# A change to a kernel

A Trainium2 kernel in raw Bass. Each change is traced through the code before it is run; then its result is given, and at the end why.

## The inputs

From the reference program:

~~~python
D_MODEL = 1024
BATCH = 1
SEQ = 512
DEPTH = 1
HEAD_DIM = 64
ROPE_THETA = 10000.0
NORM_EPS = 1e-6
NEG_INF = -1e30
DIFF_HEADS = 4
DIFF_V_DIM = 2 * HEAD_DIM
DIFF_WIDTH = DIFF_HEADS * DIFF_V_DIM
Q_BLOCK = 128
NSA_HEADS = 8
NSA_KV_GROUPS = 2
NSA_HEADS_PER_GROUP = NSA_HEADS // NSA_KV_GROUPS
NSA_WIDTH = NSA_HEADS * HEAD_DIM
KV_COLS = NSA_KV_GROUPS * HEAD_DIM
CMP_BLOCK = 32
CMP_STRIDE = 16
CMP_HIDDEN = 4 * HEAD_DIM
SLC_BLOCK = 64
SLC_TOPK = 16
WINDOW = 512
NSA_Q_BLOCK = 64
N_BRANCHES = 3
MIX_WIDTH = DIFF_WIDTH + NSA_WIDTH
IN_COLS = 2 * DIFF_HEADS * 2 * HEAD_DIM + DIFF_WIDTH + NSA_WIDTH + 6 * KV_COLS + NSA_HEADS * N_BRANCHES
D_FF = ((8 * D_MODEL + 3 * 256 - 1) // (3 * 256)) * 256
DEPTH_2 = 2
N_EVEN = (DEPTH_2 + 1) // 2
N_ODD = DEPTH_2 // 2
D_CONV_A = D_MODEL // 2
N_FOX_HEADS = (D_MODEL // 2) // HEAD_DIM
D_FOX = N_FOX_HEADS * HEAD_DIM
SHORT_CONV_WIDTH = 3
CONFORMER_CONV_WIDTH = 31
BLOCK_Q = 128
_FF_RAW = -(-8 * D_MODEL // 3)
OFF_GB = 0
def setup_inputs(seed=0):
    out = dict(first_inputs(seed))
    for name, value in second_inputs(seed + 1).items():
        if name != "x":
            out[name + "_2"] = value
    return out
def setup_inputs(seed=0):
    import zlib
    import numpy as np
    out = dict(_drawn_inputs(seed))
    spreads = {}
    factors = {'lambda_q2': 8.0,
     'k_cmp_pos': 8.0,
     'b_pw1_2': 5.798,
     'b_dw_2': 3.237,
     'ln_b_2': 6.635,
     'b_pw2_2': 3.814}
    for name, (base, spread) in spreads.items():
        noise = np.random.default_rng([zlib.crc32(name.encode()), seed]).standard_normal(out[name].shape)
        drawn = base * np.exp(spread * noise) if base else spread * noise
        out[name] = jnp.asarray(drawn.astype(out[name].dtype))
    for name, factor in factors.items():
        out[name] = (out[name] * factor).astype(out[name].dtype)
    return out
~~~

## The kernel

This version passes the check below. Parts that the changes do not touch are left out, as marked.

~~~python
import math
from contextlib import ExitStack, contextmanager
import numpy as np
import concourse.bass as bass
from concourse import mybir
P = 128
S = 512
D = 1024
KC = D // P
NB = S // P
HD = 64
F = 2816
# ... lines 13 to 18 left out
LAM_INIT = 0.8 - 0.6 * math.exp(-0.3 * 0)
# ... lines 20 to 27 stand in the diff
A_BANKS = [("kc", 0), ("vc", 1), ("vg_0", 2), ("vg_1", 3), ("vg_2", 5), ("vg_3", 4), ("nq0", 1), ("nq1", 0), ("hidden", 4), ("nq2", 2),
           ("nq3", 3), ("ks", 5), ("kw", 1), ("turned", 0), ("dv_0", 2), ("dv_1", 3), ("dv_2", 4), ("dv_3", 5), ("w2", 0)] \
    + [(name, j % 2) for j, name in enumerate(A_WOVEN)]
A_BANK = dict(A_BANKS)
ROPES = ["kc", "nq0", "nq1", "nq2", "nq3", "ks", "kw"] + A_WOVEN
TOKEN_MAJOR = [f"{v}_{b}" for v in ("vg", "dv") for b in range(4)]
VG = 2 * P + 24
CMP = 32
WOVEN = [f"{w}{c}" for c in range(1, 4) for w in ("gc", "xa", "gb")]
# ... lines 37 to 55 left out
def a_done(name):
    return A_STREAM.index(name) + 1
# ... lines 58 to 75 left out
class Count:
# ... lines 77 to 85 left out
    def loop(self, engine, times, **per):
        start = dict(self.base)
        with engine.Fori(0, times) as i:
            self.reg, self.per = i, per
            yield i
# ... lines 91 to 99 left out
A_ROUNDS = nsa_rounds(0) + nsa_rounds(1) + diff_rounds(0) + nsa_rounds(2) + diff_rounds(1) + nsa_rounds(3)[:3] + diff_rounds(2) \
    + nsa_rounds(3)[3:] + diff_rounds(3)
MIX_BANK = {("nsa", 0): 6, ("nsa", 1): 7, ("diff", 0): 6, ("nsa", 2): 7, ("diff", 1): 6, ("nsa", 3): 7, ("diff", 2): 6, ("diff", 3): 6}
SET_BEGINS = {key: min(r for r, steps in enumerate(A_ROUNDS) if steps[0][:2] == key) for key in MIX_BANK}
SET_ENDS = sorted((max(r for r, steps in enumerate(A_ROUNDS) if steps[0][:2] == key),) + key for key in MIX_BANK)
# ... lines 105 to 111 stand in the diff
    return sum(step[-1] + 1 for step in steps) * P
def steps_upto(rounds, r):
    return sum(map(len, rounds[:r]))
def round_col(r):
    kind, head, b, i = A_ROUNDS[r][0]
    if kind == "diff":
        return 16 * 4 + 8 * head + 2 * i
    return 16 * head + 2 * steps_upto(nsa_rounds(head), nsa_rounds(head).index(A_ROUNDS[r]))
def step_col(r, k):
    return round_col(r) + (2 * k if A_ROUNDS[r][0][0] == "nsa" else 2 * (A_ROUNDS[r][k][3] - A_ROUNDS[r][0][3]))
def combined_by_dve(r):
    return A_ROUNDS[r][0][0] == "diff" and A_ROUNDS[r][0][3] == NB - 1
# ... lines 124 to 126 left out
def copies_by_dve(upto):
    return sum(steps[0][0] == "nsa" for steps in A_ROUNDS[:upto])
FOX_ROUNDS = [r for c in (0, 2) for r in ([(c, 3)], [(c, 0), (c, 2)], [(c + 1, 3)], [(c + 1, 0), (c + 1, 2)], [(c, 1), (c + 1, 1)])]
FOX_ENDS = (4, 9)
WEAVE = [(3, 7)] * 4 + [(5,)] * 5
WOVEN_ROUNDS = [[sum(map(len, WEAVE[:j])) + k for k in range(len(WEAVE[j]))] for j in range(len(WOVEN))]
def woven_bank(first, j):
    return (first + j % 2) % 4
# ... lines 135 to 140 stand in the diff
FINAL_BY_DVE = (0, 3, 6, 9, 12, 15)
def of_half(k):
    return slice((k // KC) * H, (k // KC + 1) * H)
def two_blocks(nc, xt, cols_in, tabs_in, angles_in, w8, w11, decay_rows, out):
    ctx = ExitStack()
    with ctx:
# ... lines 147 to 228 left out
        row_sum_b = sb("row_sum_b", [P, 32], F32, region)
        inv_sum_b = sb("inv_sum_b", [P, 32], F32, region)
# ... lines 231 to 254 left out
        unit_done, column_added, row_spread, pivot_added, ln_columns, mean_spread = (
            sem(s) for s in ("unit_done", "column_added", "row_spread", "pivot_added", "ln_columns", "mean_spread"))
# ... lines 257 to 266 left out
        fox_maxed, fox_coef, fox_copied_dve = (sem(s) for s in ("fox_maxed", "fox_coef", "fox_copied_dve"))
        fox_exped, fox_copied_act, fox_weighed, fox_values = (
            sem(s) for s in ("fox_exped", "fox_copied_act", "fox_weighed", "fox_values"))
# ... lines 270 to 315 left out
        def _(sp):
# ... lines 317 to 319 left out
            def load(tiles, source, i, j):
# ... lines 321 to 324 left out
                sp.dma_start(raw[:, slot, 0:tiles * P], source[i]).then_inc(weights_landed[slot], 16)
# ... lines 326 to 352 left out
        def _(pool):
            n = Count()
            def split(tiles, j):
                slot, w = j % SLOTS, tiles * P
                pool.wait_ge(weights_landed[j % RAW], n.take(f"landed_{j % RAW}", 16))
                if n.base.get("units", 0) >= SLOTS:
                    pool.wait_ge(unit_done, n.now("units", 1 - SLOTS))
# ... lines 360 to 362 left out
                pool.wait_ge(high_split, n.take("units"))
# ... lines 364 to 389 left out
            def weigh_pairs(rounds):
                for r in rounds:
# ... lines 392 to 404 left out
                    if steps[0][0] == "diff":
                        pool.wait_ge(second_weighed, n.now("second_weighed"))
                        w = width(steps)
                        ins = nc.gpsimd.tensor_tensor(e_ring[:, 0, r % 4, 0:w], e_ring[:, 0, r % 4, 0:w], e_ring[:, 1, r % 4, 0:w], ALU.add)
                    ins.then_inc(weighed, 1)
            def weigh_fox(rounds):
                for r in rounds:
                    if r >= len(FOX_ROUNDS):
                        continue
                    steps = FOX_ROUNDS[r]
                    pool.wait_ge(fox_coef, r + 1)
                    for k, (step, off) in enumerate(zip(steps, places(steps))):
                        part, c, w = slice(off, off + (step[1] + 1) * P), 2 * (steps_upto(FOX_ROUNDS, r) + k), (step[1] + 1) * P
                        ins = nc.gpsimd.tensor_tensor(e_fox[:, :, r % 4, part], e_fox[:, :, r % 4, part],
                                                      inv_sum_b[:, c:c + 2].unsqueeze(2).to_broadcast([P, 2, w]), ALU.mult)
                    ins.then_inc(fox_weighed, 1)
            ends, u = [], 0
            for tiles, count in SEGMENTS:
                cuts = [(at + TOGETHER, add_norm) for at in NORMS_AT[:-1] if u < at + TOGETHER <= u + count]
                if u == 0:
                    first = A_UNITS - len(A_WOVEN) + SLOTS
                    after = [list(r) for r in A_WOVEN_ROUNDS[1:]] + [list(range(A_LEFT, len(A_ROUNDS)))]
                    cuts[0:0] = [(first, lambda: weigh_pairs(A_WOVEN_ROUNDS[0]))] \
                        + [(first + j + 1, lambda rounds=rounds: weigh_pairs(rounds)) for j, rounds in enumerate(after)]
                if u == NORMS_AT[1]:
                    first = u + len(B_ORDER) - len(WOVEN) + SLOTS
                    cuts[1:1] = [(first + j, lambda rounds=rounds: weigh_fox(rounds)) for j, rounds in enumerate(WOVEN_ROUNDS)]
# ... lines 432 to 435 left out
                for at, action in cuts:
                    ends.append((tiles, at, action))
                if (cuts or [(None, None)])[-1][0] != u + count:
                    ends.append((tiles, u + count, None))
                u += count
            for tiles, end, action in ends:
                count = end - n.base.get("units", 0)
                peel = SLOTS if n.base.get("units", 0) == 0 else 0
                for j in range(peel):
                    if j == 0:
                        split_first(tiles)
                    else:
                        split(tiles, j)
                times, rest = divmod(count - peel, SLOTS)
                phase = n.base.get("units", 0)
                per = {f"landed_{j}": 16 * SLOTS // RAW for j in range(RAW)}
                if times:
                    with n.loop(pool, times, units=SLOTS, **per):
                        for j in range(SLOTS):
                            split(tiles, phase + j)
                for j in range(rest):
                    split(tiles, phase + j)
# ... lines 458 to 461 left out
        def _(pe):
# ... lines 463 to 467 left out
            def next_unit():
                slot = n.base.get("units_split", 0) % SLOTS
                pe.wait_ge(units_split, n.take("units_split"))
                return [lambda t, w=w: w[:, slot, t * P:(t + 1) * P] for w in (w_hi, w_lo)]
# ... lines 472 to 477 left out
            def feature_unit(h, tiles=UNIT, first=True, last=True, bank=None, width=S, k_wait=None):
                w = next_unit()
                for t in range(tiles):
                    if k_wait is not None:
                        pe.wait_ge(h_low, k_wait + t + 1)
                    mm = three(psum[:, bank, 0:width], [w[0](t), w[1](t)], h(t), first and t == 0,
                               last and t == tiles - 1)
                mm.then_inc(unit_done, 1)
# ... lines 486 to 495 left out
            def col_stat():
                n.take("squared", KC)
                pe.wait_ge(summed, n.take("summed", KC - 1))
                add_columns(total, True, True)
# ... lines 500 to 513 left out
            def last_unit(h, tiles, banks, first):
                w = next_unit()
                for t in range(tiles):
                    mm = three(psum[:, banks[0], 0:H], [w[0](t), w[1](t)], [part[:, 0:H] for part in h(t)], first and t == 0, t == tiles - 1)
# ... lines 518 to 522 left out
                for t in range(tiles):
                    mm = three(psum[:, banks[1], H:S], [w[0](t), w[1](t)], [part[:, H:S] for part in h(t)], first and t == 0, t == tiles - 1)
                    if t == 2:
                        row_stat((0, 1))
                mm.then_inc(unit_done, 1)
            def opening(order, h, before=None):
# ... lines 529 to 535 stand in the diff
                    c = order[t]
                    return three(psum[:, banks[u], :], [units[u][0](c), units[u][1](c)], h(c), t == 0, t == KC - 1)
                for t in range(KC - 2):
# ... lines 539 to 546 stand in the diff
                    part(u, KC - 1).then_inc(unit_done, 1)
            def opening_by_halves():
                banks, units = [], []
                for u in range(TOGETHER):
                    banks.append(next_bank())
                    units.append(next_unit())
                start = n.base["h_low"]
                n.take("h_low", 2 * KC)
                for k in range(2 * KC):
                    t = k % KC
                    pe.wait_ge(h_low, start + k + 1)
                    for u in range(TOGETHER):
                        mm = three(psum[:, banks[u], of_half(k)], [units[u][0](t), units[u][1](t)], [h_hi[:, t, of_half(k)], h_lo[:, t, of_half(k)]],
                                   t == 0, t == KC - 1)
                        if k == 2 * KC - 1:
                            mm.then_inc(unit_done, 1)
# ... lines 563 to 566 left out
                bank, unit = next_bank(), next_unit()
                for t in range(KC):
                    mm = three(psum[:, bank, :], [unit[0](t), unit[1](t)], h_of(t), t == 0, t == KC - 1)
                    if t == 2:
                        col_stat()
                    if t == 5:
                        row_stat()
                mm.then_inc(unit_done, 1)
            def w_out(order=tuple(range(KC)), h=h_of, before=None):
                opening(order, h, before)
                for u in range(KC - OPEN - 1):
# ... lines 578 to 580 left out
            def swiglu():
                opening_by_halves()
                times = (2 * FC - OPEN) // 4
# ... lines 584 to 597 left out
                w = next_unit()
# ... lines 599 to 602 left out
                mm.then_inc(unit_done, 1)
# ... lines 604 to 607 left out
            def wait_set_read(kind, head, low_start):
                if kind == "diff":
                    pe.wait_ge(head_done, head + 1)
                else:
                    pe.wait_ge(h_low, low_start + head + 1)
            def pair_turn(r):
                steps = A_ROUNDS[r]
                if combined_by_dve(r):
                    pe.wait_ge(combined, sum(combined_by_dve(q) for q in range(r + 1)))
                else:
                    pe.wait_ge(weighed, sum(not combined_by_dve(q) for q in range(r + 1)))
                if r:
                    copied(r)
                for p in range(0, width(steps), P):
                    for m in range(2 if steps[0][0] == "nsa" else 1):
                        mm = pe.transpose(psum[:, 4 + m, p:p + P], e_ring[:, m, r % 4, p:p + P], ident)
                mm.then_inc(pair_transposed, 1)
            def pair_scores(r):
                steps = A_ROUNDS[r]
                if r:
                    pe.wait_ge(pair_maxed, 2 * steps_upto(A_ROUNDS, r))
# ... lines 629 to 636 left out
            def pair_mix(r, low_start):
                steps = A_ROUNDS[r]
                kind, head = steps[0][:2]
                bank, first, last = MIX_BANK[kind, head], r == SET_BEGINS[kind, head], (r, kind, head) in SET_ENDS
                copied(r + 1)
                if r == 0:
                    pe.wait_ge(cmp_weighed, NB)
                if first and done_before(kind, head):
                    wait_set_read(*done_before(kind, head), low_start)
                if first and kind == "nsa":
                    pe.wait_ge(cmp_turned, 2)
                    for g in range(2):
                        pe.matmul(psum[g * HD:(g + 1) * HD, bank, :], v_cmp[:, g, head * HD:(head + 1) * HD],
                                  t_cmp[:, g, :], start=True, stop=False, skip_group_check=True)
                for k, (step, off) in enumerate(zip(steps, places(steps))):
                    b, i = step[2:]
                    for j in range(i + 1):
                        part = slice(off + j * P, off + (j + 1) * P)
                        if kind == "diff":
                            mm = pe.matmul(psum[:, bank, i * P:(i + 1) * P], t_ring[:, r % 2, 0, part],
                                           v_diff[:, j, head * P:(head + 1) * P], start=j == 0, stop=j == i)
                        for g in range(2 if kind == "nsa" else 0):
                            mm = pe.matmul(psum[g * HD:(g + 1) * HD, bank, i * P:(i + 1) * P],
                                           v_nsa[:, b - 1, j, g * HD:(g + 1) * HD], t_ring[:, r % 2, g, part],
# ... lines 661 to 672 stand in the diff
                    copied(len(A_ROUNDS))
# ... lines 674 to 681 left out
            def woven_pairs():
                low_start = n.base["h_low"]
                for j, name in enumerate(A_WOVEN):
                    if name == "dk0":
                        pe.wait_ge(cmp_turned, 2)
                    bank, w = free_bank(name), next_unit()
                    for t in range(KC):
                        mm = three(psum[:, bank, :], [w[0](t), w[1](t)], h_of(t), t == 0, t == KC - 1)
                        if t == KC - 1:
                            mm.then_inc(unit_done, 1)
                        if t in A_WEAVE[j]:
                            pair_round(A_WOVEN_ROUNDS[j][A_WEAVE[j].index(t)], low_start)
                        if j == 0 and t in (2, 4):
                            cmp_turn(t // 4)
                for t in range(A_LEFT, len(A_ROUNDS) + 1):
                    pair_round(t, low_start)
# ... lines 698 to 710 stand in the diff
                pe.wait_ge(fox_copied_act, upto)
                pe.wait_ge(fox_copied_dve, upto)
            def fox_turn(r):
                pe.wait_ge(fox_weighed, r + 1)
                if r:
                    fox_copied(r)
                for p in range(0, width(FOX_ROUNDS[r]), P):
                    for m in range(2):
                        mm = pe.transpose(psum[:, 4 + m, p:p + P], e_fox[:, m, r % 4, p:p + P], ident)
                mm.then_inc(fox_transposed, 1)
            def fox_scores(r, first):
                steps = FOX_ROUNDS[r]
                if r:
                    pe.wait_ge(fox_maxed, 2 * steps_upto(FOX_ROUNDS, r))
# ... lines 725 to 738 left out
            def fox_mix(r):
                steps = FOX_ROUNDS[r]
                fox_copied(r + 1)
                if r in (5, 7):
                    pe.wait_ge(h_low, n.base["h_low"] + (1 if r == 5 else 2))
                for step, off in zip(steps, places(steps)):
                    c, i = step
                    for j in range(i + 1):
                        for g in range(2):
                            mm = pe.matmul(psum[g * HD:(g + 1) * HD, 6 + c % 2, i * P:(i + 1) * P],
                                           v_fox[:, j, (2 * c + g) * HD:(2 * c + g + 1) * HD], t_fox[:, r % 2, g, off + j * P:off + (j + 1) * P],
# ... lines 750 to 761 stand in the diff
                    if j >= 2:
# ... lines 763 to 766 left out
                    w = next_unit()
                    for t in range(KC):
                        mm = three(psum[:, woven_bank(first, j), :], [w[0](t), w[1](t)], h_of(t), t == 0, t == KC - 1)
                        if t == KC - 1:
                            mm.then_inc(unit_done, 1)
                        if t in WEAVE[j]:
                            fox_round(WOVEN_ROUNDS[j][WEAVE[j].index(t)], first)
                pe.wait_ge(evacuated, n.now("group"))
                pe.wait_ge(fox_maxed, 2 * steps_upto(FOX_ROUNDS, len(FOX_ROUNDS)))
            def free_bank(name):
# ... lines 777 to 780 left out
                elif earlier and earlier[-1] in TOKEN_MAJOR:
                    pe.wait_ge(v_out, TOKEN_MAJOR.index(earlier[-1]) + 1)
# ... lines 783 to 789 stand in the diff
                    pe.wait_ge(units_split, n.take("units_split"))
                    for t in range(tiles):
                        part = slice(t * width, (t + 1) * width)
                        for b in range(NB):
                            if first_bank is not None:
                                bank = first_bank + b
                            else:
                                bank = free_bank(f"{name}_{b}") if k == 0 else A_BANK[f"{name}_{b}"]
# ... lines 798 to 806 stand in the diff
                    free_bank("hidden")
                for kind in range(2):
# ... lines 809 to 817 left out
                    mm.then_inc(unit_done, 1)
            def turn_hidden():
                pe.wait_ge(hid_read, 1)
                bank = free_bank("turned")
                for m in range(2):
                    for kind in range(2):
                        place = slice(m * P + kind * HD, m * P + (kind + 1) * HD)
                        mm = pe.matmul(psum[:, bank, place], hid_rows[:, kind, m * P:(m + 1) * P], both_halves[:], start=True, stop=True)
                mm.then_inc(hid_turned, 1)
            def second_layer():
                bank = free_bank("w2")
                w = next_unit()
# ... lines 830 to 837 left out
                mm.then_inc(unit_done, 1)
            def cmp_scores():
                pe.wait_ge(w2_read, 1)
                pe.wait_ge(rope_added, ROPES.index("nq3") + 1)
# ... lines 842 to 848 left out
            def cmp_turn(half):
                pe.wait_ge(cmp_weighed, 2 * half + 2)
                pe.wait_ge(rope_added, ROPES.index("kw") + 1)
                if half:
                    pe.wait_ge(cmp_turned, 1)
                for g in range(2):
                    for i in range(2):
                        mm = pe.transpose(psum[:, A_BANK["kw"], (2 * g + i) * P:(2 * g + i + 1) * P], e_ring[:, 0, 2 * half + i, g * P:(g + 1) * P], ident)
                mm.then_inc(cmp_transposed, 1)
            def feature(name, k_wait=None):
                feature_unit(h_of, bank=free_bank(name), k_wait=k_wait)
# ... lines 860 to 865 left out
            for t in range(KC + 3):
                for u, c in ((0, t), (1, t - 3)):
# ... lines 868 to 873 left out
                    mm = three(psum[:, u, :], [w_hi[:, u, c * P:(c + 1) * P], w_lo[:, u, c * P:(c + 1) * P]], h_of(c), c == 0, c == KC - 1)
# ... lines 875 to 906 stand in the diff
            woven_units()
# ... lines 908 to 923 left out
            for name in CONFORMER[OPEN:]:
# ... lines 925 to 951 left out
        def _(act):
            n = Count()
            def copy(out_ap, in_ap, **kw):
                return nc.scalar.activation(out_ap, in_ap, ACT.Copy, **kw)
# ... lines 956 to 965 left out
            def last_square(k, j, bias):
                kw = dict(bias=col(bias, KC - 1)) if bias else {}
                act.wait_ge(unit_done if j else half_done, NORMS_AT[k] if j else k + 1)
                place, bank = slice(j * H, (j + 1) * H), n.base["evacuated"] % 4
                nc.scalar.activation(squares[:, 1, place], psum[:, bank, place], ACT.Square, **kw).then_inc(squared, 1)
# ... lines 971 to 998 left out
            def swiglu(m, k):
# ... lines 1000 to 1007 left out
                with n.loop(act, FC // 2 - 1, evacuated=4, hidden=2) as i:
                    chunk(i * 2 + 2)
# ... lines 1010 to 1016 stand in the diff
                    if r >= 2:
                        act.wait_ge(pair_mixed, r - 1)
                    copy(t_ring[:, r % 2, 0, 0:w], psum[:, 4, 0:w]).then_inc(pair_copied_act, 1)
                if t < len(A_ROUNDS):
                    steps = A_ROUNDS[t]
                    for k, (step, off) in enumerate(zip(steps, places(steps))):
                        c, part = step_col(t, k), slice(off, off + (step[3] + 1) * P)
                        for m in range(2):
                            act.wait_ge(pair_maxed, 2 * (steps_upto(A_ROUNDS, t) + k) + m + 1)
# ... lines 1026 to 1032 stand in the diff
                        copy(nsa_out[:, head, :], psum[:, MIX_BANK[kind, head], :]).then_inc(h_high, 1)
                    elif r == end and head == 3:
                        act.wait_ge(pair_mixed, r + 1)
                        nc.scalar.activation(total[:], psum[:, MIX_BANK[kind, head], :], ACT.Square).then_inc(diff_squared, 1)
                    elif r == end + 1 and kind == "diff" and head < 3:
# ... lines 1038 to 1051 left out
            def turned_high(c):
# ... lines 1053 to 1059 stand in the diff
                    if r >= 2:
                        act.wait_ge(fox_mixed, r - 1)
                    copy(t_fox[:, r % 2, 0, 0:w], psum[:, 4, 0:w]).then_inc(fox_copied_act, 1)
                if t < len(FOX_ROUNDS):
                    steps = FOX_ROUNDS[t]
                    for k, (step, off) in enumerate(zip(steps, places(steps))):
                        done, part = steps_upto(FOX_ROUNDS, t) + k, slice(off, off + (step[1] + 1) * P)
                        for m in range(2):
                            act.wait_ge(fox_maxed, 2 * done + m + 1)
# ... lines 1069 to 1075 stand in the diff
                        copy(fox_hi[:, c, :], psum[:, 6 + c % 2, :]).then_inc(h_high, 1)
# ... lines 1077 to 1092 left out
            def shift(name):
                r = ROPES.index(name)
                act.wait_ge(rope_parted, r + 1)
                for p in range(0, P, 32):
                    ins = copy(psum[p:p + 32, A_BANK[name], :], tmp[p ^ 32:(p ^ 32) + 32, r % 2, :])
                ins.then_inc(rope_shifted, 1)
# ... lines 1099 to 1101 left out
            def cmp_copy(half):
                act.wait_ge(cmp_transposed, half + 1)
                copy(t_cmp[:, :, 2 * half * P:2 * (half + 1) * P], psum[:, A_BANK["kw"], :].rearrange("p (g q) -> p g q", g=2)).then_inc(cmp_turned, 1)
            shift("kc")
            act.wait_ge(col_ready, 1)
            act.wait_ge(unit_done, a_done("vg2"))
            for b in range(NB):
                bank, scale = A_BANK[f"vg_{b}"], scale_col[:, b:b + 1]
                copy(v_nsa[:, :, b, :], psum[:, bank, 0:2 * P].rearrange("p (w f) -> p w f", w=2), scale=scale)
                copy(gates[:, b, :], psum[:, bank, 2 * P:VG], scale=scale).then_inc(v_out, 1)
# ... lines 1112 to 1114 left out
            shift("nq0")
            act.wait_ge(v_out, NB)
            nc.scalar.activation(gates[:], gates[:], ACT.Sigmoid).then_inc(gates_ready, 1)
# ... lines 1118 to 1130 stand in the diff
            for b in range(NB):
                copy(v_diff[:, b, :], psum[:, A_BANK[f"dv_{b}"], :], scale=scale_col[:, b:b + 1]).then_inc(v_out, 1)
            for j, name in enumerate(A_WOVEN):
# ... lines 1134 to 1137 left out
                    pair_round(t)
# ... lines 1139 to 1145 stand in the diff
                if t == len(A_ROUNDS) + 1:
# ... lines 1147 to 1164 left out
            act.wait_ge(unit_done, NORMS_AT[1] + B_ORDER.index("v3") + 1)
# ... lines 1166 to 1172 stand in the diff
                if c == 0:
                    act.wait_ge(unit_done, NORMS_AT[1] + len(B_ORDER))
# ... lines 1175 to 1201 left out
            def move(c):
                for g in range(2):
                    rows, others = slice(g * HD, (g + 1) * HD), slice((1 - g) * HD, (2 - g) * HD)
                    act.wait_ge(unit_done, CONFORMER_AT + CONFORMER.index(f"c{c}{'ab'[g]}") + 1)
# ... lines 1206 to 1255 left out
        def _(dve):
# ... lines 1257 to 1266 left out
            def root_and_spread():
                dve.wait_ge(rooted, n.take("rooted"))
                v.reciprocal(scale_col[:], root[:]).then_inc(col_ready, 1)
# ... lines 1270 to 1285 left out
            def half_inverse(place):
                dve.wait_ge(rooted, n.take("rooted"))
                v.reciprocal(scale_col[:, place], root[:, place]).then_inc(col_ready, 1)
# ... lines 1289 to 1297 left out
            def norm(m, post, pre, units, bias=None):
# ... lines 1299 to 1327 left out
                n.take("unit_done", units)
# ... lines 1329 to 1366 left out
            def group(u=1):
                bank = n.base.get("evacuated", 0) % 4
                dve.wait_ge(unit_done, n.take("unit_done", u))
                n.take("evacuated")
                return psum[:, bank, :]
            def outputs(m, units, bias=None):
                for c in range(KC - 1):
                    source = group(units)
# ... lines 1375 to 1379 left out
            def swiglu(m):
# ... lines 1381 to 1391 left out
                with n.loop(dve, FC // 2 - 1, unit_done=4, evacuated=4, silu_ready=2, hidden_high=2) as i:
# ... lines 1393 to 1404 left out
            def pair_coef(r):
                kind, head, b, i = A_ROUNDS[r][0]
                count, c = len(A_ROUNDS[r]), round_col(r)
                dve.wait_ge(pair_exped, 2 * steps_upto(A_ROUNDS, r + 1))
                if kind == "diff":
                    rows = slice(i, i + 2 * count - 1, 2)
                    sums, inv, out = (a[:, 64 + 8 * head:72 + 8 * head].rearrange("p (i m) -> p i m", m=2)[:, rows, :] for a in (row_sum, inv_sum, coef))
                    v.reciprocal(inv, sums).then_inc(coef_step, 1)
                    dve.wait_ge(coef_step, n.take("coef_step"))
                    v.scalar_tensor_tensor(out[:, :, 0:1], sums[:, :, 0:1], lam[:, 5:6], inv[:, :, 1:2], ALU.mult, ALU.mult).then_inc(coef_ready, 1)
                    if combined_by_dve(r):
                        dve.wait_ge(coef_ready, r + 1)
                        v.scalar_tensor_tensor(e_ring[:, 0, r % 4, :], e_ring[:, 1, r % 4, :], coef[:, c:c + 1],
                                               e_ring[:, 0, r % 4, :], ALU.mult, ALU.add).then_inc(combined, 1)
                else:
                    part = slice(c, c + 2 * count)
                    gate = gates[:].rearrange("p i (m h b) -> p i h b m", m=2, b=3)
                    if count == 1:
                        gate = gate[:, i:i + 1, head, b, :]
                    else:
                        gate = gate[:, 0:3:2, head, b, :] if i == 0 else gate[:, i, head, 1:3, :]
                    v.reciprocal(inv_sum[:, part], row_sum[:, part]).then_inc(coef_step, 1)
                    dve.wait_ge(coef_step, n.take("coef_step"))
# ... lines 1428 to 1434 stand in the diff
                    if r >= 2:
                        dve.wait_ge(pair_mixed, r - 1)
                    v.tensor_copy(t_ring[:, r % 2, 1, 0:w], psum[:, 5, 0:w]).then_inc(pair_copied_dve, 1)
                if t < len(A_ROUNDS):
                    steps = A_ROUNDS[t]
# ... lines 1440 to 1442 left out
                    for k, (step, off) in enumerate(zip(steps, places(steps))):
                        c, w = step_col(t, k), (step[3] + 1) * P
# ... lines 1445 to 1451 stand in the diff
                    elif kind == "diff" and head < 3 and r == end:
                        inv = inv_sum[:, 64 + 8 * head:72 + 8 * head:2]
                        dve.wait_ge(pair_mixed, r + 1)
                        v.tensor_tensor(dqk[:, head, :].rearrange("p (b e) -> p b e", b=NB),
                                        psum[:, MIX_BANK[kind, head], :].rearrange("p (b e) -> p b e", b=NB),
# ... lines 1457 to 1464 stand in the diff
            def first_mean():
                dve.wait_ge(diff_summed, 3)
                v.tensor_scalar(diff_ms[:, 3, 0:12], diff_ms[:, 0, 0:12], 1.0 / P, EPS_RMS, ALU.mult, ALU.add).then_inc(diff_mean, 1)
            def first_inverse():
                dve.wait_ge(diff_rooted, 1)
                v.reciprocal(diff_ms[:, 1, 0:12], diff_ms[:, 2, 0:12]).then_inc(diff_inverted, 1)
# ... lines 1471 to 1479 left out
            def last_scaled(inv):
                sums, bank = slice(12, 16), MIX_BANK["diff", 3]
                dve.wait_ge(diff_rooted, 2)
                v.reciprocal(diff_ms[:, 1, sums], diff_ms[:, 2, sums]).then_inc(diff_inverted, 1)
                dve.wait_ge(diff_inverted, 2)
                v.tensor_tensor(diff_ms[:, 0, sums], diff_ms[:, 1, sums], inv, ALU.mult).then_inc(diff_weight, 1)
                dve.wait_ge(diff_weight, 3)
# ... lines 1487 to 1493 stand in the diff
                    if r >= 2:
                        dve.wait_ge(fox_mixed, r - 1)
                    v.tensor_copy(t_fox[:, r % 2, 1, 0:w], psum[:, 5, 0:w]).then_inc(fox_copied_dve, 1)
                if t < len(FOX_ROUNDS):
                    steps, done = FOX_ROUNDS[t], steps_upto(FOX_ROUNDS, t)
                    if t == 0:
                        dve.wait_ge(decay_landed, 16)
                    if t >= 4:
                        dve.wait_ge(fox_transposed, t - 3)
                    dve.wait_ge(fox_scored, t + 1)
                    for k, (step, off) in enumerate(zip(steps, places(steps))):
                        c, w, place = step[0], (step[1] + 1) * P, 2 * (done + k)
# ... lines 1506 to 1523 stand in the diff
# ... lines 1524 to 1548 left out
            def rope_parts(name):
                r = ROPES.index(name)
                scale = -HD ** -0.5 if name[1] == "q" else 1.0
                dve.wait_ge(unit_done, a_done(name))
# ... lines 1553 to 1557 left out
            def rope_sum(name):
# ... lines 1559 to 1562 left out
                if name == "kc":
# ... lines 1564 to 1571 left out
            def rope(name, between=lambda: None):
                rope_parts(name)
                between()
                rope_sum(name)
            def place_vc():
                dve.wait_ge(unit_done, a_done("vc"))
                bank = psum[:, A_BANK["vc"], :]
# ... lines 1579 to 1599 left out
            def cmp_softmax(i):
# ... lines 1601 to 1620 left out
                v.reciprocal(cmp_small[:, 2, i, :], cmp_small[:, 1, i, :]).then_inc(cmp_step, 1)
# ... lines 1622 to 1630 left out
            rope("kc", place_vc)
            add_positions(0)
            add_positions(1)
            rope_parts("nq0")
# ... lines 1635 to 1645 stand in the diff
            for g in range(2):
# ... lines 1647 to 1653 left out
            n.take("unit_done", A_UNITS)
            dve.wait_ge(later_set, 2)
            for j, name in enumerate(A_WOVEN):
                for t in A_WOVEN_ROUNDS[j][:-1]:
                    pair_round(t)
                rope_parts(name)
# ... lines 1660 to 1666 stand in the diff
                if t == len(A_ROUNDS) + 1:
# ... lines 1668 to 1728 left out
            n.take("unit_done", 4)
# ... lines 1730 to 1736 left out
            for j, name in enumerate(WOVEN):
# ... lines 1738 to 1744 stand in the diff
                    conv_rest(c - 1)
                dve.wait_ge(unit_done, n.take("unit_done"))
                n.take("evacuated")
# ... lines 1748 to 1760 stand in the diff
                n.take("h_low")
# ... lines 1762 to 1769 left out
            def conv_taps(count):
                acc = psum[:, TAP_BANK, :]
                for t in range(n.base.get("taps", 0), n.take("taps", count)):
                    c, k = divmod(t, TAPS)
                    if k == 0:
# ... lines 1775 to 1777 left out
                        elif c:
# ... lines 1779 to 1854 left out
            v.reciprocal(scale_col[:], root[:]).then_inc(col_ready, 1)
# ... lines 1856 to 1909 left out
def lay_out(a):
# ... lines 1911 to 1917 left out
    w2 = np.zeros((P, 8, P), np.float32)
# ... lines 1919 to 1931 left out
    vg = np.concatenate([of_rows[:, :, chunk["vs"]], of_rows[:, :, chunk["vw"]], of_rows[:, :, 22 * P:22 * P + 24]], axis=2)
# ... lines 1933 to 1941 left out
            wide.append(w2 if name == "w2" else tiles_of(w_in, all8, A_CHUNK[name]))
# ... lines 1943 to 2010 left out
~~~

## The check

Each version is built for the chip and then run in the instruction-level simulator with its race detector on. The run must end, and the outputs must be finite and agree with the reference within bounds. A version can fail by a data race, a semaphore race, a deadlock, NaN or inf, wrong values, a read of memory that it has not written, or a refusal by the build. The simulator fills memory that was never written with NaN and refuses most reads of bytes that still belong to an earlier tile.

## Change 1, to the kernel above

~~~diff
--- before.py
+++ after.py
@@ -20,8 +20,8 @@
 UNIT, DOWN_UNIT = 8, FC // 2
 SLOTS, RAW = 4, 4
 A_WOVEN = [f"{w}{c}" for c in range(4) for w in ("dq", "dk")]
-A_STREAM = ["kc", "vc", "vg0", "vg1", "vg2", "nq0", "nq1", "ck0", "cv0", "nq2", "ck1", "cv1", "nq3", "ck2", "cv2", "ks", "ck3", "cv3",
-            "kw", "dv0", "w2", "dv1", "dv2", "dv3"] + A_WOVEN
+A_STREAM = ["kc", "vc", "vg0", "vg1", "vg2", "nq0", "nq1", "ck0", "cv0", "nq2", "nq3", "ck1", "cv1", "ks", "ck2", "cv2", "kw",
+            "ck3", "cv3", "dv0", "w2", "dv1", "dv2", "dv3"] + A_WOVEN
 A_CHUNK = {**{f"{w}{c}": 4 * j + c for j, w in enumerate(("dq", "dk", "dv", "nq")) for c in range(4)},
            "kc": 16, "vc": 17, "ks": 18, "vs": 19, "kw": 20, "vw": 21, "gates": 22}
 A_UNITS = len(A_STREAM)
@@ -105,7 +105,8 @@
 A_WEAVE = [(5, 7)] + [(1, 3, 5, 7)] * 6 + [(3, 7)]
 A_WOVEN_ROUNDS = [[sum(map(len, A_WEAVE[:j])) + k for k in range(len(A_WEAVE[j]))] for j in range(len(A_WOVEN))]
 A_LEFT = sum(map(len, A_WEAVE))
-ROUND_TURN, ROUND_MIX = 2, 3
+PAIR_TURN, PAIR_MIX = 3, 4
+FOX_TURN, FOX_MIX = 2, 3
 def places(steps):
     return [sum(step[-1] + 1 for step in steps[:k]) * P for k in range(len(steps))]
 def width(steps):
@@ -135,6 +136,7 @@
 def fox_bank(first, m):
     return (first + 2 + m) % 4
 OPEN = 4
+OPENED_LATE = 2
 TOGETHER = 3
 H = S // 2
 SUMS = KC - 2
@@ -529,7 +531,8 @@
                 banks, units = [], []
                 for u in range(OPEN):
                     banks.append(next_bank())
-                    units.append(next_unit())
+                    if u < OPEN - 1:
+                        units.append(next_unit())
                 start = n.base.get("h_low", 0)
                 n.take("h_low", KC)
                 def part(u, t):
@@ -539,8 +542,14 @@
                     if before:
                         before(t)
                     pe.wait_ge(h_low, start + t + 1)
-                    for u in range(OPEN):
+                    for u in range(OPEN - 1):
                         part(u, t)
+                    if t == OPENED_LATE:
+                        units.append(next_unit())
+                    for k in range(t + 1 if t == OPENED_LATE else 0):
+                        part(OPEN - 1, k)
+                    if t > OPENED_LATE:
+                        part(OPEN - 1, t)
                 pe.wait_ge(h_low, start + KC)
                 for u in range(OPEN):
                     part(u, KC - 2)
@@ -661,12 +670,12 @@
                                            start=False, stop=last and k == len(steps) - 1 and j == i, skip_group_check=True)
                 mm.then_inc(pair_mixed, 1)
             def pair_round(t, low_start):
-                if 0 <= t - ROUND_TURN < len(A_ROUNDS):
-                    pair_turn(t - ROUND_TURN)
+                if 0 <= t - PAIR_TURN < len(A_ROUNDS):
+                    pair_turn(t - PAIR_TURN)
                 if t < len(A_ROUNDS):
                     pair_scores(t)
-                if 0 <= t - ROUND_MIX < len(A_ROUNDS):
-                    pair_mix(t - ROUND_MIX, low_start)
+                if 0 <= t - PAIR_MIX < len(A_ROUNDS):
+                    pair_mix(t - PAIR_MIX, low_start)
             def turn_diff(head):
                 if head == 0:
                     pe.wait_ge(h_low, n.base["h_low"] - KC + 4)
@@ -698,13 +707,13 @@
                 pe.wait_ge(rope_added, len(ROPES))
                 pe.wait_ge(pair_maxed, 2 * steps_upto(A_ROUNDS, len(A_ROUNDS)))
                 def between(t):
-                    if t < 2:
+                    if t < 3:
                         pair_round(len(A_ROUNDS) + 1 + t, low_start)
-                    if t == 2:
+                    if t == 3:
                         turn_diff(0)
                         turn_diff(1)
                         turn_diff(2)
-                    if t == 5:
+                    if t == 6:
                         turn_diff(3)
                 w_out((4, 5, 6, 7, 0, 1, 2, 3), nsa_of, between)
             def fox_copied(upto):
@@ -750,12 +759,12 @@
                                            start=j == 0, stop=j == i, skip_group_check=True)
                 mm.then_inc(fox_mixed, 1)
             def fox_round(t, first):
-                if 0 <= t - ROUND_TURN < len(FOX_ROUNDS):
-                    fox_turn(t - ROUND_TURN)
+                if 0 <= t - FOX_TURN < len(FOX_ROUNDS):
+                    fox_turn(t - FOX_TURN)
                 if t < len(FOX_ROUNDS):
                     fox_scores(t, first)
-                if 0 <= t - ROUND_MIX < len(FOX_ROUNDS):
-                    fox_mix(t - ROUND_MIX)
+                if 0 <= t - FOX_MIX < len(FOX_ROUNDS):
+                    fox_mix(t - FOX_MIX)
             def woven_units():
                 first = n.base["group"]
                 for j in range(len(WOVEN)):
@@ -783,7 +792,7 @@
                 elif earlier:
                     pe.wait_ge({"vc": vc_read, "hidden": hid_read, "turned": hid_silu, "w2": w2_read}[earlier[-1]], 1)
                 return A_BANK[name]
-            def token_units(name, tiles_of_unit, width, first_bank=None):
+            def token_tiles(name, tiles_of_unit, width, first_bank=None):
                 k = 0
                 for u, tiles in enumerate(tiles_of_unit):
                     slot = n.base.get("units_split", 0) % SLOTS
@@ -798,9 +807,10 @@
                             block = slice(b * P, (b + 1) * P)
                             mm = three(psum[:, bank, 0:width], [h_hi[:, k, block], h_lo[:, k, block]],
                                        [w_hi[:, slot, part], w_lo[:, slot, part]], k == 0, k == KC - 1)
+                        if t == tiles - 1:
+                            mm.then_inc(unit_done, 1)
+                        yield k
                         k += 1
-                    mm.then_inc(unit_done, 1)
-                    yield u
             def compress(q):
                 if q == 0:
                     pe.wait_ge(tok_low, 2)
@@ -875,32 +885,32 @@
                     if c == KC - 1:
                         mm.then_inc(unit_done, 1)
             pe.wait_ge(lam_exped, 1)
-            for u in token_units("vg", (3, 3, 2), VG):
-                if u == 0:
-                    col_stat()
-                if u == 1:
+            col_stat()
+            for k in token_tiles("vg", (3, 3, 2), VG):
+                if k == 1:
                     row_stat()
             feature("nq0")
             feature("nq1")
             compress(0)
             feature("nq2")
+            feature("nq3")
             compress(1)
-            feature("nq3")
+            feature("ks")
             compress(2)
-            feature("ks")
+            feature("kw")
             compress(3)
-            feature("kw")
-            turn_hidden()
-            for u in token_units("dv", (2, 2, 2, 2), 4 * P):
-                if u == 0:
+            for k in token_tiles("dv", (2, 2, 2, 2), 4 * P):
+                if k == 0:
+                    turn_hidden()
+                elif k == 1:
                     second_layer()
-                if u == 1:
+                elif k == 2:
                     cmp_scores()
             woven_pairs()
             swiglu()
             opening_by_halves()
             pe.wait_ge(row_ready, 3)
-            for u in token_units("v", (2, 2, 2, 2), 4 * P, first_bank=4):
+            for k in token_tiles("v", (2, 2, 2, 2), 4 * P, first_bank=4):
                 pass
             for name in B_ORDER[OPEN + 4:-len(WOVEN)]:
                 feature_unit(h_of, bank=next_bank())
@@ -1010,7 +1020,7 @@
                     chunk(i * 2 + 3)
                 outputs(m, k)
             def pair_round(t):
-                r = t - ROUND_TURN
+                r = t - PAIR_TURN
                 if 0 <= r < len(A_ROUNDS):
                     w = width(A_ROUNDS[r])
                     act.wait_ge(pair_transposed, r + 1)
@@ -1026,7 +1036,7 @@
                             nc.scalar.activation(e_ring[:, m, t % 4, part], e_ring[:, m, t % 4, part], ACT.Exp, scale=-1.0,
                                                  bias=neg_max[:, c + m:c + m + 1], accum_out=row_sum[:, c + m:c + m + 1])\
                                 .then_inc(pair_exped, 1)
-                r = t - ROUND_MIX - 1
+                r = t - PAIR_MIX
                 for end, kind, head in SET_ENDS:
                     if r == end and kind == "nsa":
                         act.wait_ge(pair_mixed, r + 1)
@@ -1053,7 +1063,7 @@
                 act.wait_ge(o_turned, n.take("o_turned"))
                 copy(h_hi[:, c, :], psum[:, TURN_BANK[c], :], scale=subln_s[:, 0:1]).then_inc(h_high, 1)
             def fox_round(t):
-                r = t - ROUND_TURN
+                r = t - FOX_TURN
                 if 0 <= r < len(FOX_ROUNDS):
                     w = width(FOX_ROUNDS[r])
                     act.wait_ge(fox_transposed, r + 1)
@@ -1069,7 +1079,7 @@
                             nc.scalar.activation(e_fox[:, m, t % 4, part], e_fox[:, m, t % 4, part], ACT.Exp, scale=-1.0,
                                                  bias=neg_max_b[:, 2 * done + m:2 * done + m + 1], accum_out=row_sum_b[:, 2 * done + m:2 * done + m + 1])\
                                 .then_inc(fox_exped, 1)
-                r = t - ROUND_MIX - 1
+                r = t - FOX_MIX
                 if r in FOX_ENDS:
                     act.wait_ge(fox_mixed, r + 1)
                     for c in (FOX_ROUNDS[r][0][0], FOX_ROUNDS[r][1][0]):
@@ -1118,13 +1128,13 @@
             for name in ("nq1", "nq2", "nq3"):
                 shift(name)
             shift("ks")
+            shift("kw")
             act.wait_ge(unit_done, a_done("cv3"))
             copy(hid_rows[:].rearrange("p k m -> p (k m)"), psum[:, A_BANK["hidden"], :]).then_inc(hid_read, 1)
             act.wait_ge(hid_turned, 1)
             nc.scalar.activation(hid[:], psum[:, A_BANK["turned"], 0:2 * P].rearrange("p (m c) -> p m c", m=2), ACT.Silu).then_inc(hid_silu, 1)
             act.wait_ge(hid_silu, 1)
             copy(hid_hi[:], hid[:]).then_inc(hid_high, 1)
-            shift("kw")
             for i in range(NB):
                 cmp_exp(i)
             act.wait_ge(unit_done, a_done("dv3"))
@@ -1139,7 +1149,7 @@
                 shift(name)
                 for t in A_WOVEN_ROUNDS[j][-1:]:
                     pair_round(t)
-            for t in range(A_LEFT, len(A_ROUNDS) + ROUND_MIX + 2):
+            for t in range(A_LEFT, len(A_ROUNDS) + PAIR_MIX):
                 pair_round(t)
                 if t == len(A_ROUNDS):
                     diff_root(0, slice(0, 12))
@@ -1166,7 +1176,7 @@
             for b in range(NB):
                 copy(v_fox[:, b, :], psum[:, 4 + b, :], scale=scale_col[:, b:b + 1]).then_inc(fox_values, 1)
             n.take("evacuated", len(B_ORDER) - 4)
-            for t in range(len(FOX_ROUNDS) + ROUND_MIX + 2):
+            for t in range(len(FOX_ROUNDS) + FOX_MIX):
                 fox_round(t)
             for c in range(4):
                 act.wait_ge(mix_step, 5 * (c + 1))
@@ -1428,7 +1438,7 @@
                     v.tensor_tensor(coef[:, part].rearrange("p (k m) -> p k m", m=2), gate,
                                     inv_sum[:, part].rearrange("p (k m) -> p k m", m=2), ALU.mult).then_inc(coef_ready, 1)
             def pair_round(t):
-                r = t - ROUND_TURN
+                r = t - PAIR_TURN
                 if 0 <= r < len(A_ROUNDS) and A_ROUNDS[r][0][0] == "nsa":
                     w = width(A_ROUNDS[r])
                     dve.wait_ge(pair_transposed, r + 1)
@@ -1445,7 +1455,9 @@
                         for m in range(2):
                             v.tensor_tensor_reduce(e_ring[:, m, t % 4, off:off + w], psum[:, 2 + m, off:off + w], later[:, S - w:S], 1.0, -NEG,
                                                    ALU.add, ALU.min, accum_out=neg_max[:, c + m:c + m + 1]).then_inc(pair_maxed, 1)
-                r = t - ROUND_MIX - 1
+                if t < len(A_ROUNDS):
+                    pair_coef(t)
+                r = t - PAIR_MIX
                 for end, kind, head in SET_ENDS:
                     if kind == "nsa" and r == end:
                         low_of_bank(nsa_out[:, NSA_LOW[head], :], nsa_out[:, head, :], MIX_BANK[kind, head])
@@ -1457,8 +1469,6 @@
                                         inv.unsqueeze(2).to_broadcast([P, NB, P]), ALU.mult).then_inc(head_done, 1)
                     elif kind == "diff" and head < 3 and r == end + 2:
                         sum_diff(head)
-                if t < len(A_ROUNDS):
-                    pair_coef(t)
             def sum_diff(head):
                 dve.wait_ge(diff_squared, head + 1)
                 v.tensor_reduce(diff_ms[:, 0, 4 * head:4 * head + 4], total[:].rearrange("p (b e) -> p b e", b=NB), AX, ALU.add).then_inc(diff_summed, 1)
@@ -1487,7 +1497,7 @@
                 v.tensor_tensor(dqk[:, 3, :].rearrange("p (b e) -> p b e", b=NB), psum[:, bank, :].rearrange("p (b e) -> p b e", b=NB),
                                 diff_ms[:, 0, sums].unsqueeze(2).to_broadcast([P, NB, P]), ALU.mult).then_inc(head_done, 1)
             def fox_round(t, first):
-                r = t - ROUND_TURN
+                r = t - FOX_TURN
                 if 0 <= r < len(FOX_ROUNDS):
                     w = width(FOX_ROUNDS[r])
                     dve.wait_ge(fox_transposed, r + 1)
@@ -1506,18 +1516,17 @@
                         for m in range(2):
                             v.tensor_tensor_reduce(e_fox[:, m, t % 4, off:off + w], psum[:, fox_bank(first, m), off:off + w], decay[:, 2 * c + m, 0:w],
                                                    1.0, -NEG, ALU.add, ALU.min, accum_out=neg_max_b[:, place + m:place + m + 1]).then_inc(fox_maxed, 1)
-                r = t - ROUND_MIX - 1
+            def fox_ends(t):
+                if t < len(FOX_ROUNDS):
+                    part = slice(2 * steps_upto(FOX_ROUNDS, t), 2 * steps_upto(FOX_ROUNDS, t + 1))
+                    dve.wait_ge(fox_exped, part.stop)
+                    v.reciprocal(inv_sum_b[:, part], row_sum_b[:, part]).then_inc(fox_coef, 1)
+                r = t - FOX_MIX
                 if r in FOX_ENDS:
                     for c in (FOX_ROUNDS[r][0][0], FOX_ROUNDS[r][1][0]):
                         dve.wait_ge(h_high, n.take("h_high"))
                         v.tensor_tensor(fox_lo[:, c, :], psum[:, 6 + c % 2, :], fox_hi[:, c, :].bitcast(F32), ALU.subtract).then_inc(h_low, 1)
                         n.take("h_low")
-            def fox_coefs(t):
-                if t >= len(FOX_ROUNDS):
-                    return
-                part = slice(2 * steps_upto(FOX_ROUNDS, t), 2 * steps_upto(FOX_ROUNDS, t + 1))
-                dve.wait_ge(fox_exped, part.stop)
-                v.reciprocal(inv_sum_b[:, part], row_sum_b[:, part]).then_inc(fox_coef, 1)
             v.memset(ones[:], 1.0).then_inc(set_up, 1)
             v.memset(v_cmp[:], 0.0)
             v.memset(tok_parts[:, :, :, 2 * S:2 * S + 8].bitcast(F32), 0.0).then_inc(pads_set, 1)
@@ -1635,11 +1644,10 @@
             low_tokens(0)
             low_tokens(1)
             rope_sum("nq0")
-            for name in ("nq1", "nq2", "nq3", "ks"):
+            for name in ("nq1", "nq2", "nq3", "ks", "kw"):
                 rope(name)
             dve.wait_ge(hid_high, 1)
             v.tensor_tensor(hid_lo[:], hid[:], hid_hi[:].bitcast(F32), ALU.subtract).then_inc(hid_low, 1)
-            rope("kw")
             dve.wait_ge(unit_done, a_done("w2"))
             bank = psum[:, A_BANK["w2"], :]
             v.tensor_copy(k_cmp[:], bank[:, 0:2 * CMP])
@@ -1660,7 +1668,7 @@
                 for t in A_WOVEN_ROUNDS[j][-1:]:
                     pair_round(t)
                 rope_sum(name)
-            for t in range(A_LEFT, len(A_ROUNDS) + ROUND_MIX + 1):
+            for t in range(A_LEFT, len(A_ROUNDS) + PAIR_MIX):
                 pair_round(t)
                 if t == len(A_ROUNDS):
                     first_mean()
@@ -1738,7 +1746,7 @@
                 c = int(name[2])
                 for t in WOVEN_ROUNDS[j][:-1]:
                     fox_round(t, first)
-                    fox_coefs(t)
+                    fox_ends(t)
                 if len(WOVEN_ROUNDS[j]) == 1:
                     fox_round(WOVEN_ROUNDS[j][0], first)
                 if name[:2] == "gc" and c > 1:
@@ -1748,13 +1756,12 @@
                 conv_in(name, psum[:, woven_bank(first, j), :])
                 if len(WOVEN_ROUNDS[j]) > 1:
                     fox_round(WOVEN_ROUNDS[j][-1], first)
-                fox_coefs(WOVEN_ROUNDS[j][-1])
+                fox_ends(WOVEN_ROUNDS[j][-1])
                 if name[:2] == "xa":
                     conv_product()
                 elif name[:2] == "gb":
                     conv_first(c)
             conv_rest(3)
-            fox_round(len(FOX_ROUNDS) + ROUND_MIX, first)
             for c in range(4):
                 dve.wait_ge(h_high, n.take("h_high"))
                 v.tensor_tensor(h_lo[:, c, :], y_conv[:, c, :], h_hi[:, c, :].bitcast(F32), ALU.subtract).then_inc(h_low, 1)
~~~

### Trace

1. Hunks, in order.
- A_STREAM: nq3 moves before ck1, ks before ck2, and kw before ck3.
- Constants: pairs get PAIR_TURN 3 and PAIR_MIX 4. Fox keeps 2 and 3. OPENED_LATE is 2.
- `opening`: the fourth unit is taken at t == 2 (`units_split`, `h_low`, four psum banks).
- PE `pair_round`: new lags (banks 2 to 7, `e_ring`, `t_ring`).
- `between`: tail rounds at t < 3, turn_diff(0..2) at t == 3, and turn_diff(3) at t == 6 (`o_turned`, `h_high`, `h_low`).
- PE `fox_round`: renamed constants.
- `token_tiles`: yields per tile. `col_stat`, `row_stat`, `turn_hidden` and `cmp_scores` move.
- PE calls: features are reordered against compress.
- ACT: the pair and fox set ends use new constants, shift("kw") is earlier, and the loop ends change.
- DVE: `pair_coef` runs before the set ends, `fox_ends` replaces `fox_coefs`, rope("kw") is earlier, and the trailing fox_round is gone.

2. Stream order. PE now runs nq0, nq1, compress(0), nq2, nq3, compress(1), ks, compress(2), kw, compress(3), dv. A_STREAM reads nq0, nq1, ck0, cv0, nq2, nq3, ck1, cv1, ks, ck2, cv2, kw, ck3, cv3, dv0, w2. They agree, so every `a_done(name)` names the right `unit_done` count. The host packing takes its order from the names. `A_BANKS` is unchanged: nq2 uses bank 2, nq3 bank 3, ks bank 5, kw bank 1 and hidden bank 4. The hidden group accumulates alone in its bank.

3. Does the earlier kw cycle? kw takes bank 1 after nq0, which is already roped. ACT does shift("kw") before waiting for cv3, and DVE ropes kw before `dve.wait_ge(hid_high, 1)`. The PE feature kw precedes compress(3), so neither engine waits on something behind kw. This order holds.

4. `token_tiles` for dv. For k = 0 all four banks are claimed; dv_2 in bank 4 waits `hid_read` 1. ACT supplies that after cv3, before it needs `hid_turned`. Then turn_hidden writes bank 0. After k = 1 the dv0 unit has its `unit_done`, and second_layer takes the next unit, w2, as the stream says. After k = 2 cmp_scores runs in the middle of dv1; no `next_unit` shows in its printed lines, and 842 to 848 are left out. `slot` is read at the start of each unit, so dv1 gets its own slot. For vg, col_stat waits on `summed`; the bodies of the statistics are partly left out.

5. Pair ring, middle trip t = 10. PE runs turn(7), scores(10), mix(6). DVE writes `e_ring` slot 10 % 4 = 2, last used by round 6. PE turned round 6 in its round 9, before scores(10), and the TensorE page of the Trainium skill says matmuls complete in program order, so a signal from scores(10) covers that turn. The exact wait at lines 1440 to 1442 is left out. The `t_ring` copy of round 7 waits `pair_mixed` r - 1 = 6, meaning rounds 0 to 5 are mixed; round 5 held slot 1. That is right.

6. Set ends. ACT at t = 10 treats r = 6; where such an r ends an nsa set, it waits `pair_mixed` r + 1, which PE gives in its own round t. PE mix(6) needs `copied(7)`, covering rounds 0 to 6; those copies were made by ACT and DVE round 9. There is no loop. With `pair_coef(t)` first on DVE, it waits for ACT's exps of t, which ACT issues before its set-end wait; no cycle appears.

7. Fox. ACT and DVE treat r = t - 3 in round t. WEAVE gives 4*2 + 5*1 = 13 rounds, t = 0..12, and 12 - 3 = 9 is the second of FOX_ENDS. ACT runs range(10 + 3), also up to 12. PE's mix(5) comes at its round 8 and waits for the first extra `h_low`, given in DVE's fox_ends(7). Removing `fox_round(len(FOX_ROUNDS) + ROUND_MIX, first)` loses nothing, since both ends are already covered.

8. Late unit in `opening`. At t = 0 and 1 three units run. At t = 2 the fourth is taken and does k = 0, 1, 2; at t = 3, 4, 5 it does one part each. Then KC-2 and KC-1 run for all four. Each bank gets its parts in order 0 to 7, and `start=` falls on part 0. The order of `units_split` takes is kept.

9. Tail of the pairs. Let L = len(A_ROUNDS). woven_pairs ends at pair_round(L). `between` adds L+1, L+2, L+3 at t = 0, 1, 2. The last mix is round L-1 at L-1+4 = L+3, so it is covered. ACT and DVE run to L + 3 as well.

10. Is every turn_diff reached? The caller is `for t in range(KC - 2):` with `before(t)`. KC = D // P = 8, so t takes 0, 1, 2, 3, 4, 5. At t = 3 come turn_diff(0), (1) and (2). turn_diff(3) now stands under `if t == 6:`. No call with 6 is made; the parts KC-2 and KC-1 are issued after the loop without `before`. In the old text it stood under t == 5, the last value. No other printed line calls turn_diff(3).

11. What waits on it? w_out's order is (4, 5, 6, 7, 0, 1, 2, 3), so the last four chunks are the turned diff heads. ACT's turned_high has `act.wait_ge(o_turned, n.take("o_turned"))` before the copy that increments `h_high`; the low halves of the heads follow from that. For head 3 the transposes are never issued, so `o_turned` stays one turn short and the eighth `h_low` of this opening never comes. PE after its loop stands at `pe.wait_ge(h_low, start + KC)`, that is start + 8, while at most start + 7 can arrive. ACT waits for PE on `o_turned`, and PE waits on `h_low`.

12. Could PE get past by another increment? The four nsa lows and heads 0 to 2 make seven. DVE's later `h_low` work follows this output projection, which needs PE's `unit_done`. Nothing printed supplies an eighth. The turn_diff body (674 to 681) is left out, but it is called per head and cannot run uncalled.

13. Weighing. The reordered stream, the ring with lag 3 and the fox ends trace cleanly on printed lines. The fault in steps 10 and 11 depends on no timing: `before` never sees 6. The forecast is a hang in the first block's output projection, with PE waiting on `h_low` and ACT on `o_turned`.

Verdict before the run: it deadlocks (chance of passing: 3 in 100).

### Result

The version deadlocked.

~~~text
DeadlockException: Deadlock detected!
simulate(): machine quiescent with 50 timeline(s) still parked — deadlock:
  core 0 I-10617: parked on SemWait { wait: SyncWait { sync_type: semaphore, id: 197, ant_name: Some("h_high"), wait_mode: sem_ge_imm, wait_value: Some(16), wait_reg: None }, receive_overhead_ns: 7 }
  core 0 I-12246: parked on SemWait { wait: SyncWait { sync_type: semaphore, id: 115, ant_name: Some("units_split"), wait_mode: sem_ge_reg, wait_value: None, wait_reg: Some("SP_tmp_69") }, receive_overhead_ns: 0 }
  core 0 I-3191: parked on SemWait { wait: SyncWait { sync_type: semaphore, id: 163, ant_name: Some("h_low"), wait_mode: sem_ge_imm, wait_value: Some(16), wait_reg: None }, receive_overhead_ns: 29 }
[cut]
~~~

## Trying a fix

Steps 10 and 11 found this: `before` stops at t = 5, so `turn_diff(3)` never runs. The `h_high` 16 wait is likely DVE's for head 3 and the `h_low` 16 wait PE's start + KC; the reg wait on `units_split` is likely downstream. The message is cut.

~~~diff
--- before.py
+++ after.py
@@ -714,5 +714,5 @@
                         turn_diff(1)
                         turn_diff(2)
-                    if t == 6:
+                    if t == 5:
                         turn_diff(3)
                 w_out((4, 5, 6, 7, 0, 1, 2, 3), nsa_of, between)
~~~

The loop does reach t = 5, after the last pair round at t = 2 and the other heads at t = 3, so head 3 is turned before PE waits for start + KC. ACT and DVE reach its set end at L + 3 without needing later PE work. The remaining risk is a fault in left-out lines behind the first: the statistics at their new places, the `e_ring` wait, or the fox ends. The printed counts agree, so passing is likely. Chance of passing: 83 in 100.

The patched version passed the check.

The run confirms that with `turn_diff(3)` issued at t = 5 the hang is gone and nothing it hid fails; the patched version was not run on a chip. The patch cures the fault. It gives up one line of the change: PE again turns head 3 ahead of the opening's parts at t = 5, which queue behind it. Which engines held the two waits at 16 was inferred: the message names no engine there, and DVE's wait for head 3 and the count at which `start` stands are not printed. No hunk was tested alone.

## Why change 1 failed

The rule comes from the code: a wait needs its increments, and a step dispatched by index exists only for an index that the caller passes. Before the change `turn_diff(3)` stood at t = 5, the last value of `range(KC - 2)`, so the move of one place took it past the end.

A chip would hang too (not run): the Trainium skill's page on debugging hangs lists an unsatisfiable set of semaphore waits as a usual cause.

The trace in hindsight. The forecast was right. Step 10 decided it by listing t = 0 to 5 against `if t == 6:`, and step 11 followed the missing turn to `start + KC`. Step 12's count holds: four nsa lows and heads 0 to 2 make seven. Steps 3, 4, 5 and 12 lean partly on left-out lines (`free_bank`, the `cmp_scores` body, the wait before `e_ring` reuse, the `turn_diff` body). The patched version keeps the reordered stream, the pair lags of 3 and 4 and the fox ends, so those doubts are settled for the simulator only.

To carry over. When a change shifts steps that a callback dispatches by index, list every index its caller really passes, and check that each moved branch is still reached before the wait that depends on it.
